# Two-layer trunk of gated feed-forwards and attention mixers with convolution and pooling

A Trainium2 kernel in Tile, and a series of changes to it. Each change is traced through the code, then its result is given.

The kernel carries a 256 × 1024 activation through six phases: four gated feed-forwards, one mixer with attention and a convolution, and one mixer with attention and windowed pooling. Weights arrive by DMA as a list of units in `plan`; ScalarE rounds each to a `hi` part, a subtraction leaves `lo`, and `take()` hands the pairs out in order from four slots per tag. TensorE accumulates the products in PSUM "mm" banks, of which there are four. Transposes and scores use separate tags of two banks each. Dependences follow the order of the code, and the `manual_schedule` around `even_rest` keeps VectorE and TensorE in that order while generators such as `steps` and `conv` interleave their work.

## The inputs

The reference program's inputs, by name, type and shape:

~~~text
x: float32 [1, 256, 1024]
norm_g: float32 [2, 3, 1024]
ffn_w_gate: float32 [2, 2, 1024, 2752]
ffn_w_up: float32 [2, 2, 1024, 2752]
ffn_w_down: float32 [2, 2, 2752, 1024]
ev_w_in: float32 [1, 1024, 1792]
ev_w_out: float32 [1, 1024, 1024]
ev_conv_w: float32 [1, 31, 512]
ev_conv_b: float32 [1, 512]
ev_ln_g: float32 [1, 512]
ev_ln_b: float32 [1, 512]
ev_q_norm_g: float32 [1, 64]
ev_k_norm_g: float32 [1, 64]
ev_sinks: float32 [1, 8]
od_w_in: float32 [1, 1024, 2048]
od_w_out: float32 [1, 1024, 1024]
od_q_norm_g: float32 [1, 64]
od_k_norm_g: float32 [1, 64]
od_pool_w: float32 [1, 4, 128, 128]
od_pool_scale: float32 [1, 512]
~~~

## The kernel

This version passes the check below.

~~~python
from contextlib import ExitStack
from functools import partial
from itertools import islice
import concourse.bass as bass
import concourse.tile as tile
from concourse import mybir
from concourse._compat import with_exitstack
F32 = mybir.dt.float32
F32R = mybir.dt.float32r
I32 = mybir.dt.int32
AF = mybir.ActivationFunctionType
ALU = mybir.AluOpType
AX = mybir.AxisListType
PSUM = bass.MemoryType.PSUM
EPS = 1e-6
NEG = -1e30
LOW = -3.0e38
D = 1024
S = 256
FF = 2752
TAPS = 31
PAD = TAPS - 1
POOLS = (2, 4, 8, 16)
WB = 4
LAG = 2
CUT = 2
PRIO = 400
PADB = 16
@with_exitstack
def tile_trunk(ctx: ExitStack, tc: tile.TileContext, x, norm_g, w_gate, w_up, w_down,
               ev_in, ev_out, conv_w, conv_b, ln_g, ln_b, ev_qg, ev_kg, sinks,
               od_in, od_out, od_qg, od_kg, pool_w, pool_scale,
               c_ident, c_even, c_odd, c_band, out):
    nc = tc.nc
    const = ctx.enter_context(tc.tile_pool(name="const", bufs=1))
    raws = ctx.enter_context(tc.tile_pool(name="raws", bufs=3))
    splits = ctx.enter_context(tc.tile_pool(name="splits", bufs=WB))
    acts = ctx.enter_context(tc.tile_pool(name="acts", bufs=1))
    work = ctx.enter_context(tc.tile_pool(name="work", bufs=1))
    small = ctx.enter_context(tc.tile_pool(name="small", bufs=2))
    psum = ctx.enter_context(tc.tile_pool(name="psum", bufs=1, space=PSUM))
    def slot(name, half="h"):
        return acts.tile([128, 512], F32, name=name, tag="st" + half, bufs=12)
    def bank(name):
        return psum.tile([128, 512], F32, name=name, tag="mm", bufs=4)
    def sbank(name):
        return psum.tile([128, 512], F32, name=name, tag="sc", bufs=2)
    def tbank(name):
        return psum.tile([128, 512], F32, name=name, tag="tr", bufs=2)
    def nat(name):
        return work.tile([128, 512], F32, name=name, tag="nat", bufs=8)
    def sm(name, n):
        return small.tile([128, n], F32, name=name, tag=f"s{n}", bufs=8 if n < 8 else 3)
    ident = const.tile([128, 128], F32, name="ident")
    nc.gpsimd.dma_start(out=ident, in_=c_ident)
    vec_n = nat("vec_n")[:48, 0:128]
    nc.scalar.dma_start(out=vec_n, in_=norm_g.rearrange("l n (c p) -> (l n c) p", p=128))
    xs = [[const.tile([128, 512], F32, name=f"x{t}{d}") for d in range(2)] for t in range(2)]
    for d in range(2):
        for t in range(2):
            nc.sync.dma_start(out=xs[t][d], in_=x[0, t * 128:(t + 1) * 128, d * 512:(d + 1) * 512])
    vec_o = nat("vec_o")[:20, 0:128]
    vec_c = nat("vec_c")[:124, 0:128]
    sink_b = const.tile([128, 8], F32, name="sink_b")
    m_even = const.tile([128, 256], F32, name="m_even")
    m_odd = const.tile([128, 256], F32, name="m_odd")
    pw = const.tile([128, 4, 128], F32, name="pw")
    def columns(src, rows, name):
        ps = tbank("ps_" + name)
        nc.tensor.transpose(ps[:, :rows], src, ident[:rows, :rows])
        dst = const.tile([128, rows], F32, name=name)
        nc.vector.tensor_copy(dst, ps[:, :rows])
        return dst
    g_n = columns(vec_n, 48, "g_n")
    plan = []
    def add_unit(shape, parts):
        plan.append((shape, parts))
    def ffn_units(l, f):
        for fg in range(5):
            for w in (w_gate, w_up):
                for kh in range(2):
                    add_unit((4, 512), [(0, 128, slice(0, 512),
                             w[l, f, kh * 512:(kh + 1) * 512, fg * 512:(fg + 1) * 512])])
        for kh in range(2):
            add_unit((4, 384), [
                (0, 128, slice(192 * i, 192 * i + 192), w[l, f, kh * 512:(kh + 1) * 512, 2560:2752])
                for i, w in enumerate((w_gate, w_up))])
        for d in range(2):
            for fg in range(5):
                add_unit((4, 512), [(0, 128, slice(0, 512),
                         w_down[l, f, fg * 512:(fg + 1) * 512, d * 512:(d + 1) * 512])])
            add_unit((2, 512), [("tail", 0, slice(0, 512), w_down[l, f, 2560:2752, d * 512:(d + 1) * 512])])
    def in_units(w, cuts):
        for cut in cuts:
            for kh in range(2):
                parts, at = [], 0
                for c0, n in cut:
                    parts.append((0, 128, slice(at, at + n), w[0, kh * 512:(kh + 1) * 512, c0:c0 + n]))
                    at += n
                add_unit((4, at), parts)
    def out_units(w, permuted):
        for kh in (1, 0):
            for d in range(2):
                ws = w[0, kh * 512:(kh + 1) * 512, d * 512:(d + 1) * 512]
                if kh and permuted:
                    add_unit((4, 512), [(64 * s, 64 * s + 64, slice(0, 512), ws[s * 256:(s + 1) * 256])
                                        for s in range(2)])
                else:
                    add_unit((4, 512), [(0, 128, slice(0, 512), ws)])
    EV_CUTS = (((512, 256), (0, 256)), ((1024, 512),), ((1536, 256),), ((768, 256), (256, 256)))
    OD_CUTS = (((0, 512),), ((512, 512),), ((1024, 512),), ((1536, 512),))
    ffn_units(0, 0)
    ev0 = len(plan)
    in_units(ev_in, EV_CUTS)
    out_units(ev_out, True)
    ffn_units(0, 1)
    ffn_units(1, 0)
    od0 = len(plan)
    in_units(od_in, OD_CUTS)
    out_units(od_out, False)
    ffn_units(1, 1)
    on_pool = set(range(od0 + 10, od0 + 15))
    ready = []
    cursor = [0]
    def prepare(n):
        while len(ready) < min(n, len(plan)):
            run(unit())
    def unit():
        i = len(ready)
        steps = []
        (kc, cols), parts = plan[i]
        raw = raws.tile([128, 4, 512], F32, name="raw")
        hi = splits.tile([128, 4, 512], F32R, name="hi", tag="hi")
        lo = splits.tile([128, 4, 512], F32R, name="lo", tag="lo")
        tail = parts[0][0] == "tail"
        sub = nc.gpsimd if i in on_pool else nc.vector
        cut = 1 if i < 2 else CUT
        pieces = [(k, k + cut) for k in range(0, kc, cut)]
        if not tail:
            for k0, k1 in [(0, kc)] if i >= 2 else pieces:
                for p0, p1, cs, src in parts:
                    nc.sync.dma_start(out=raw[p0:p1, k0:k1, cs],
                                      in_=src.rearrange("(c p) n -> p c n", p=p1 - p0)[:, k0:k1])
            for k0, k1 in [(0, kc)] if i in on_pool else pieces:
                r, h, o = (w[:, k0:k1, :cols] for w in (raw, hi, lo))
                steps.append(partial(nc.scalar.activation, h, r, AF.Copy))
                steps.append(partial(sub.tensor_tensor, o, r, h.bitcast(F32), op=ALU.subtract))
        else:
            src = parts[0][3]
            nc.sync.dma_start(out=raw[:, 0], in_=src[0:128])
            for p in (0, 64):
                nc.sync.dma_start(out=raw[p:p + 64, 1], in_=src[128:192])
            steps.append(partial(nc.scalar.activation, hi[:, 0:2], raw[:, 0:2], AF.Copy))
            steps.append(partial(sub.tensor_tensor, lo[:, 0:2], raw[:, 0:2], hi[:, 0:2].bitcast(F32),
                                 op=ALU.subtract))
        ready.append((hi, lo))
        return steps
    def take(ahead=WB):
        prepare(cursor[0] + ahead)
        cursor[0] += 1
        return ready[cursor[0] - 1]
    def product(ps, lh, ll, hi, lo, cols, chunks, start, stop):
        for f in products(ps, lh, ll, hi, lo, cols, chunks, start, stop):
            f()
    def products(ps, lh, ll, hi, lo, cols, chunks, start, stop):
        seq = []
        for pn, k in chunks:
            seq += [(lh[:, k], hi[:, k, :cols])]
            if pn == 128:
                seq += [(ll[:, k], hi[:, k, :cols])]
        for pn, k in chunks:
            seq += [(lh[:pn, k], lo[:pn, k, :cols])]
        return [partial(nc.tensor.matmul, ps[:, :cols], a, b, start=start and i == 0, stop=stop and i == len(seq) - 1)
                for i, (a, b) in enumerate(seq)]
    FULL = [(128, k) for k in range(4)]
    def split_tile(*args, **kw):
        pair, steps = split_steps(*args, **kw)
        run(steps)
        return pair
    def split_steps(src, name, gain=None, tag="st", bufs=12):
        steps = []
        hi = acts.tile([128, 4, 128], F32R, name=name + "h", tag=tag + "h", bufs=bufs)
        lo = acts.tile([128, 4, 128], F32R, name=name + "l", tag=tag + "l", bufs=bufs)
        if gain is not None:
            xg = work.tile([128, 4, 128], F32, name="xg", tag="nat", bufs=8)
            steps.append(partial(nc.vector.tensor_tensor, xg, src, gain.unsqueeze(2).to_broadcast([128, 4, 128]),
                                 op=ALU.mult))
            src = xg
        steps.append(partial(nc.scalar.activation, hi, src, AF.Copy))
        steps.append(partial(nc.vector.tensor_tensor, lo, src, hi.bitcast(F32), op=ALU.subtract))
        return (hi, lo), steps
    def transposed(src, n=4, name="pt"):
        ps = tbank(name)
        for j in range(n):
            nc.tensor.transpose(ps[:, j * 128:(j + 1) * 128], src[:, j * 128:(j + 1) * 128], ident)
        return ps.rearrange("p (c q) -> p c q", c=4)
    def inv_sqrt(ss, scale, n, eng=nc.vector):
        v, a, r = sm("nv", n), sm("na", n), sm("nr", n)
        y = small.tile([128, n], I32, name="ny", tag=f"y{n}", bufs=2)
        eng.tensor_scalar(v, ss, scale, EPS, op0=ALU.mult, op1=ALU.add)
        eng.tensor_scalar(y, v.bitcast(I32), -0.5, float(0x5F3759DF), op0=ALU.mult, op1=ALU.add)
        eng.tensor_scalar(v, v, -0.5, None, op0=ALU.mult)
        cur = y.bitcast(F32)
        for i in range(3):
            eng.tensor_tensor(a, cur, cur, op=ALU.mult)
            eng.tensor_tensor(a, a, v, op=ALU.mult)
            if eng is nc.vector:
                eng.scalar_tensor_tensor(r, a, 1.5, cur, op0=ALU.add, op1=ALU.mult)
            else:
                eng.tensor_scalar(a, a, 1.5, None, op0=ALU.add)
                eng.tensor_tensor(r, cur, a, op=ALU.mult)
            cur = r
        return r
    def norm_split(n, t, d, xt):
        ts = slice(t * 128, t * 128 + 128)
        src, gain = transposed(xs[t][d]), g_n[:, n * 8 + 4 * d:n * 8 + 4 * d + 4]
        xg = work.tile([128, 4, 128], F32, name="xg", tag="nat", bufs=8)
        hi, lo = xt[:, 0, :, ts], xt[:, 1, :, ts]
        return [partial(nc.vector.tensor_tensor, xg, src, gain.unsqueeze(2).to_broadcast([128, 4, 128]), op=ALU.mult),
                partial(nc.scalar.activation, hi, xg, AF.Copy),
                partial(nc.vector.tensor_tensor, lo, xg, hi.bitcast(F32), op=ALU.subtract)]
    def norm_square(t, d, ss):
        nc.scalar.activation(nat("junk"), xs[t][d], AF.Square, accum_out=ss[:, 2 * t + d:2 * t + d + 1])
    def rstd_of(ss, eng):
        s2 = sm("s2", 2)
        sv = ss.rearrange("p (t d) -> p t d", d=2)
        eng.tensor_tensor(s2, sv[:, :, 0], sv[:, :, 1], op=ALU.add)
        r = inv_sqrt(s2, 1.0 / D, 2, eng)
        return [r[:, t:t + 1] for t in range(2)]
    class Norm:
        def __init__(self, n):
            self.n, self.ss, self.xt = n, sm("ss", 4), {}
        def steps(self, t, d):
            if d not in self.xt:
                self.xt[d] = acts.tile([128, 2, 4, S], F32R, name="xt", tag="xt", bufs=2)
            return norm_split(self.n, t, d, self.xt[d])
        def part(self, t, d):
            run(self.steps(t, d))
            norm_square(t, d, self.ss)
        def finish(self, eng=nc.gpsimd):
            self.r = rstd_of(self.ss, eng)
        def parities(self):
            ps = tbank("rT")
            for t in range(2):
                nc.tensor.transpose(ps[:, t * 128:t * 128 + 128], self.r[t].to_broadcast([128, 128]), ident)
            rp, junk = sm("rp", 2), nat("junk")
            for r in range(2):
                nc.vector.tensor_tensor_reduce(junk[:, 0:128], ps[:, r:S:2], ident, 1.0, 0.0, ALU.mult, ALU.add,
                                               rp[:, r:r + 1])
            return rp
    HALVES = [slice(t * 128, t * 128 + 128) for t in range(2)]
    PARITY = [slice(r, S, 2) for r in range(2)]
    def projects(xp, cols, tokens=HALVES, ahead=WB):
        ps = [bank(f"pj{t}") for t in range(2)]
        def steps():
            for kh in range(2):
                hi, lo = take(ahead)
                for t in range(2):
                    h, l = (xp.xt[kh][:, i, :, tokens[t]] for i in range(2))
                    yield from products(ps[t], h, l, hi, lo, cols, FULL, kh == 0, kh == 1)
        return ps, steps()
    def project(xp, cols):
        ps, steps = projects(xp, cols)
        run(steps)
        return ps
    def run(steps, n=None):
        if isinstance(steps, list):
            for _ in range(len(steps) if n is None else min(n, len(steps))):
                steps.pop(0)()
        else:
            for f in islice(steps, n):
                f()
    def warm(func, src):
        t = sm("warm", 1)
        nc.scalar.activation(t, src, func)
    def ffn(xp, nxt, then=None):
        hts = [[None, None] for _ in range(6)]
        for fg in range(6):
            n = 512 if fg < 5 else 192
            if fg < 5:
                g = project(xp, 512)
                gs = [g[t] for t in range(2)]
            else:
                g = project(xp, 384)
                gs = [g[t][:, :192] for t in range(2)]
            sg = []
            for t in range(2):
                s = nat("sg")
                nc.scalar.activation(s[:, :n], gs[t], AF.Silu, scale=xp.r[t])
                sg.append(s)
            if fg == 5 and then is not None:
                warm(then, s[:, 0:1])
            us = project(xp, 512) if fg < 5 else [g[t][:, 192:384] for t in range(2)]
            for t in range(2):
                h = nat("h")
                nc.vector.scalar_tensor_tensor(h[:, :n], us[t] if fg == 5 else us[t][:, :], xp.r[t], sg[t][:, :n],
                                               op0=ALU.mult, op1=ALU.mult)
                if fg < 5:
                    hts[fg][t] = split_tile(transposed(h), "ht")
                else:
                    nc.vector.tensor_copy(h[:, 192:256], h[:, 128:192])
                    ps = transposed(h, 2)
                    hi = acts.tile([128, 4, 128], F32R, name="hth", tag="sth", bufs=12)
                    lo = acts.tile([128, 4, 128], F32R, name="htl", tag="stl", bufs=12)
                    nc.scalar.activation(hi[:, 0:1], ps[:, 0:1], AF.Copy)
                    nc.scalar.activation(hi[:64, 1], ps[:64, 1], AF.Copy)
                    nc.scalar.activation(lo[64:, 1], ps[64:, 1], AF.Copy)
                    nc.vector.tensor_tensor(lo[:, 0], ps[:, 0], hi[:, 0].bitcast(F32), op=ALU.subtract)
                    nc.vector.tensor_tensor(hi[64:, 1], ps[64:, 1], lo[64:, 1].bitcast(F32), op=ALU.subtract)
                    hts[fg][t] = (hi, lo)
        for d in range(2):
            ys = [bank(f"y{t}") for t in range(2)]
            for fg in range(6):
                hi, lo = take()
                chunks = FULL if fg < 5 else [(128, 0), (64, 1)]
                for t in range(2):
                    h, l = hts[fg][t]
                    product(ys[t], h, l, hi, lo, 512, chunks, fg == 0, fg == 5)
            for t in range(2):
                with tc.high_priority(offset=PRIO):
                    nc.vector.scalar_tensor_tensor(xs[t][d], ys[t], 0.5, xs[t][d], op0=ALU.mult, op1=ALU.add)
                after(nxt, t, d)
    def after(nxt, t, d):
        with tc.high_priority(offset=PRIO):
            after_(nxt, t, d)
    def after_(nxt, t, d):
        if nxt is None:
            nc.sync.dma_start(out=out[0, t * 128:(t + 1) * 128, d * 512:(d + 1) * 512], in_=xs[t][d])
        else:
            nxt.part(t, d)
            if t == 1 and d == 1:
                nxt.finish(nc.vector if nxt.n == 1 else nc.gpsimd)
    def head_sums(ps, r, heads, ss, name):
        n = heads * 64
        q, sq = nat(name), nat("sq")
        nc.scalar.activation(sq[:, :n], ps[:, :n], AF.Square, scale=r)
        nc.scalar.activation(q[:, :n], ps[:, :n], AF.Copy, scale=r)
        nc.vector.tensor_reduce(ss, sq[:, :n].rearrange("p (h e) -> p h e", e=64), axis=AX.X, op=ALU.add)
        return q
    def head_norm(q, rh, heads, paired=False):
        n = heads * 64
        if not paired:
            v = q[:, :n].rearrange("p (h e) -> p h e", e=64)
            nc.vector.tensor_tensor(v, v, rh.unsqueeze(2).to_broadcast([128, heads, 64]), op=ALU.mult)
            return q
        qn = nat("qn")
        v = q.rearrange("p (s c e) -> p s c e", s=2, e=64)
        w = qn.rearrange("p (c s e) -> p s c e", s=2, e=64)
        for s in range(2):
            nc.vector.tensor_tensor(w[:, s], v[:, s], rh[:, 4 * s:4 * s + 4].unsqueeze(2).to_broadcast([128, 4, 64]),
                                    op=ALU.mult)
        return qn
    def attention(qT, vn, kchunk, vcol, mask, first, fill, last=lambda nm: None):
        nm = work.tile([128, 8, 2], F32, name="nm", tag="nm", bufs=1)
        ls = work.tile([128, 8, 2], F32, name="ls", tag="ls", bufs=1)
        os_ = [bank(f"o{t}") for t in range(2)]
        p, pT = {}, {}
        def scores(i):
            c, s = divmod(i, 2)
            pr, cq = slice(64 * s, 64 * s + 64), slice(c * 128, (c + 1) * 128)
            sc = sbank("sc")
            kk = kchunk(c)[pr]
            nc.tensor.matmul(sc[:, 0:256], qT[1][pr, cq], kk, start=True, stop=True)
            nc.tensor.matmul(sc[:, 256:384], qT[0][pr, cq], kk[:, 0:128], start=True, stop=True)
            p[i] = work.tile([128, 384], F32, name="p", tag="p", bufs=4)
            init = -LOW if first is None else first(c, s)
            for t, ks, m in ((1, slice(0, 256), mask), (0, slice(256, 384), mask[:, 128:256])):
                nc.vector.tensor_tensor_reduce(p[i][:, ks], sc[:, ks], m, -1.0, init, ALU.add, ALU.min,
                                               nm[:, i, t:t + 1])
            for t, ks in ((1, slice(0, 256)), (0, slice(256, 384))):
                nc.scalar.activation(p[i][:, ks], p[i][:, ks], AF.Exp, bias=nm[:, i, t:t + 1], scale=-1.0,
                                     accum_out=ls[:, i, t:t + 1])
        def turn(i):
            ps = tbank("pp")
            for j in range(3):
                nc.tensor.transpose(ps[:, j * 128:(j + 1) * 128], p[i][:, j * 128:(j + 1) * 128], ident)
            pT[i] = work.tile([128, 3, 128], F32, name="pT", tag="pT", bufs=3)
            nc.scalar.activation(pT[i], ps[:, 0:384].rearrange("p (c q) -> p c q", c=3), AF.Copy)
        def values(i):
            oc, vc = slice(64 * i, 64 * i + 64), vcol(*divmod(i, 2))
            nc.tensor.matmul(os_[1][:, oc], pT[i][:, 0], vn[0][:, vc], start=True, stop=False)
            nc.tensor.matmul(os_[1][:, oc], pT[i][:, 1], vn[1][:, vc], start=False, stop=True)
            nc.tensor.matmul(os_[0][:, oc], pT[i][:, 2], vn[0][:, vc], start=True, stop=True)
        for i in range(8 + LAG + 1):
            if i < 8:
                scores(i)
            if 0 <= i - LAG < 8:
                turn(i - LAG)
            if 0 <= i - LAG - 1 < 8:
                values(i - LAG - 1)
            fill(i)
            if i == 7:
                last(nm)
        return os_, nm, ls
    def attention_out(os_, ls, fill=lambda t: None, first=lambda: None):
        rl = work.tile([128, 8, 2], F32, name="rl", tag="rl", bufs=1)
        nc.vector.reciprocal(rl, ls)
        on = []
        for t in range(2):
            on.append(nat("on"))
            nc.vector.tensor_tensor(on[t].rearrange("p (h e) -> p h e", e=64),
                                    os_[t].rearrange("p (h e) -> p h e", e=64),
                                    rl[:, :, t:t + 1].to_broadcast([128, 8, 64]), op=ALU.mult)
        first()
        pts = [transposed(on[t]) for t in range(2)]
        res = []
        for t in range(2):
            fill(t)
            res.append(split_tile(pts[t], "ot"))
        return res
    def mixer_banks():
        return [[bank(f"m{t}{d}") for d in range(2)] for t in range(2)]
    def mixer_first(ys, src, ahead=WB):
        for d in range(2):
            hi, lo = take(ahead)
            for t in range(2):
                yield from products(ys[t][d], *src[t], hi, lo, 512, FULL, True, False)
    def mixer_last(ys, src, nxt):
        n = 4 // len(src[0])
        todo = []
        for d in range(2):
            hi, lo = take(WB - 1)
            for t in range(2):
                for j, (h, l) in enumerate(src[t]):
                    ks = slice(n * j, n * j + n)
                    product(ys[t][d], h, l, hi[:, ks], lo[:, ks], 512, FULL[:n], False, j == len(src[t]) - 1)
                run(todo)
                nc.vector.tensor_tensor(xs[t][d], ys[t][d], xs[t][d], op=ALU.add)
                todo.append(partial(after, nxt, t, d))
            prepare(cursor[0] + WB - 1)
        return todo
    def q_to_T(qn, gain, dst):
        nc.scalar.activation(dst.rearrange("p (c q) -> p c q", c=4), transposed(qn, 4, "pq"), AF.Copy, scale=gain)
    def k_to_T(kn, gain, n, dst, t):
        ps = transposed(kn, n, "pk")
        for j in range((n + 1) // 2):
            m = min(2, n)
            nc.scalar.activation(dst[j].rearrange("p (c t q) -> p c t q", c=2, t=2)[:, :m, t],
                                 ps[:, 2 * j:2 * j + m], AF.Copy, scale=gain)
    def even_mixer(xp, nxt):
        gv = project(xp, 512)
        with tc.manual_schedule(engines={mybir.EngineType.DVE, mybir.EngineType.PE}):
            todo = even_rest(xp, nxt, gv)
        run(todo)
    def even_rest(xp, nxt, gv):
        uT = [slot("uT") for _ in range(2)]
        vT = [slot("vT", "l").rearrange("p (g q) -> p g q", g=2) for _ in range(2)]
        for c in range(2):
            nc.gpsimd.memset(uT[c][:, 0:PAD], 0.0)
            nc.gpsimd.memset(vT[c][:, :, 0:PADB], 0.0)
        wT = []
        for g in range(4):
            for h in range(4):
                w = slot("wT", "hl"[h % 2]).rearrange("p (j c) -> p j c", c=64)
                nc.gpsimd.tensor_tensor(w, eye2.unsqueeze(1).to_broadcast([128, 8, 64]),
                                        taps2[:, g, 8 * h:8 * h + 8].unsqueeze(2).to_broadcast([128, 8, 64]), op=ALU.mult)
                wT.append(w)
        acc = [work.tile([128, S], F32, name=f"acc{c}", tag=f"acc{c}", bufs=1) for c in range(2)]
        def dve_tap(c, k):
            w = cw[:, k * 4 + c:k * 4 + c + 1]
            src = uT[c][:, k:k + S]
            if k:
                nc.vector.scalar_tensor_tensor(acc[c], src, w, acc[c], op0=ALU.mult, op1=ALU.add)
            else:
                nc.vector.tensor_scalar(acc[c], src, w, vo[:, c:c + 1], op0=ALU.mult, op1=ALU.add)
        def pe_conv():
            pc.append(bank("pc"))
            for g in range(4):
                for q in range(16):
                    w = wT[4 * g + q // 4][:, 2 * (q % 4):2 * (q % 4) + 2].rearrange("p i c -> p (i c)")
                    yield partial(nc.tensor.matmul, pc[0][:, g * 128:(g + 1) * 128], w,
                                  vT[g // 2][:, g % 2, q + 1:q + 129], start=q == 0, stop=q == 15)
        pc = []
        cv = work.tile([128, 4, 128], F32, name="cv", tag="cv", bufs=1)
        taps = [partial(dve_tap, c, k) for k in range(TAPS) for c in range(2)]
        conv = pe_conv()
        def gated(ps, r, dst):
            sg = nat("sg")
            nc.scalar.activation(sg[:, :256], ps[:, 0:256], AF.Sigmoid, scale=r)
            v = [w.rearrange("p (g c) -> p g c", c=64) for w in (ps[:, 256:], sg[:, :256])]
            nc.vector.scalar_tensor_tensor(dst, v[0], r, v[1], op0=ALU.mult, op1=ALU.mult)
        u = [nat("u") for t in range(2)]
        for t in range(2):
            gated(gv[t], xp.r[t], u[t][:, :256].rearrange("p (g c) -> p g c", c=64))
        qps, steps = projects(xp, 512)
        for t in range(2):
            run(steps, 9)
            pt = transposed(u[t], 2)
            for c in range(2):
                nc.scalar.activation(uT[c][:, PAD + t * 128:PAD + (t + 1) * 128], pt[:, c], AF.Copy)
        run(steps, 6)
        rp = xp.parities()
        run(taps, 4)
        run(steps)
        run(taps, 6)
        hs = work.tile([128, 20], F32, name="hs", tag="hs", bufs=1)
        kps, steps = projects(xp, 256)
        run(steps, 24)
        qns = [head_sums(qps[t], xp.r[t], 8, hs[:, 8 * t:8 * t + 8], "q") for t in range(2)]
        run(steps)
        run(taps, 2)
        gv, steps = projects(xp, 512, PARITY, WB - 1)
        run(steps, 8)
        kns = [head_sums(kps[t], xp.r[t], 2, hs[:, 16 + 2 * t:18 + 2 * t], "k") for t in range(2)]
        vn = []
        for t in range(2):
            v = work.tile([128, 512], F32, name="vn", tag="vn", bufs=2)
            nc.scalar.activation(v[:, :128], kps[t][:, 128:256], AF.Copy, scale=xp.r[t])
            vn.append(v)
        rh = inv_sqrt(hs, 1.0 / 64, 20)
        kT = work.tile([128, 512], F32, name="kT0", tag="kT0", bufs=1)
        qT = [slot("qT", "l") for t in range(2)]
        kns = [head_norm(kns[t], rh[:, 16 + 2 * t:18 + 2 * t], 2) for t in range(2)]
        qns = [head_norm(qns[t], rh[:, 8 * t:8 * t + 8], 8, paired=True) for t in range(2)]
        run(steps, 32)
        run(taps, 6)
        for t in range(2):
            k_to_T(kns[t], vo[:, 17:18], 1, [kT], t)
        run(steps, 2)
        for t in range(2):
            q_to_T(qns[t], gq_e, qT[t])
        run(steps)
        u2 = nat("u2").rearrange("p (g r c) -> p g r c", g=4, r=2)
        def fill(i):
            if i == 0:
                for r in range(2):
                    gated(gv[r], rp[:, r:r + 1], u2[:, :, r])
            elif i == 2:
                pt = transposed(u2.rearrange("p g r c -> p (g r c)"))
                for j in range(2):
                    nc.scalar.activation(vT[j][:, :, PADB:PADB + 128], pt[:, 2 * j:2 * j + 2], AF.Copy)
            elif i > 2:
                run(conv, 6)
            run(taps, 5)
            if i in (3, 6):
                prepare(cursor[0] + WB - 2 + i // 3)
        es = work.tile([128, 8, 2], F32, name="es", tag="es", bufs=1)
        def sink_terms(nm):
            nc.vector.tensor_tensor(es.rearrange("p (c s) t -> p c s t", s=2),
                                    sink_b.rearrange("p (s c) -> p c s", s=2).unsqueeze(3).to_broadcast([128, 4, 2, 2]),
                                    nm.rearrange("p (c s) t -> p c s t", s=2), op=ALU.add)
        os_, nm, ls = attention(qT, vn, lambda c: kT[:, 0:256], lambda c, s: slice(64 * s, 64 * s + 64), m_even,
                                lambda c, s: sink_n[:, 4 * s + c:4 * s + c + 1], fill, sink_terms)
        nc.scalar.activation(es, es, AF.Exp)
        warm(AF.Silu, es[:, 0, 0:1])
        nc.vector.tensor_tensor(ls, ls, es, op=ALU.add)
        run(taps)
        o = attention_out(os_, ls, lambda t: run(conv, 4), lambda: run(conv, 8))
        run(conv)
        for g in range(4):
            nc.scalar.activation(cv[:, g], pc[0][:, g * 128:(g + 1) * 128], AF.Identity, bias=bias2[:, g:g + 1])
        ys = mixer_banks()
        steps = mixer_first(ys, o, WB - 1)
        run(steps, 4)
        cps = [sbank("cn") for j in range(2)]
        for r in range(2):
            for c in range(2):
                nc.tensor.transpose(cps[0][:, r * 256 + c * 128:r * 256 + (c + 1) * 128], acc[c][:, PARITY[r]], ident)
        back = cps[1].rearrange("p (i g c) -> p g i c", i=2, g=4)
        for g in range(4):
            nc.tensor.transpose(back[:, g], cv[:, g], ident)
        of = [[cps[0][:, r * 256:(r + 1) * 256], cps[1][:, (1 - r) * 256:(2 - r) * 256]] for r in range(2)]
        st, mv = sm("st", 24), sm("mv", 4)
        for r in range(2):
            for j in range(2):
                nc.vector.bn_stats(st[:, 12 * r + 6 * j:12 * r + 6 * j + 6], of[r][j])
            nc.vector.bn_aggr(mv[:, 2 * r:2 * r + 2], st[:, 12 * r:12 * r + 12])
        r_ = inv_sqrt(mv.rearrange("p (t m) -> p t m", m=2)[:, :, 1], 1.0, 2)
        yn = [nat("yn") for r in range(2)]
        for j in range(2):
            for r in range(2):
                nc.vector.tensor_scalar(yn[r][:, j * 256:(j + 1) * 256], of[r][j], mv[:, 2 * r:2 * r + 1], r_[:, r:r + 1],
                                        op0=ALU.subtract, op1=ALU.mult)
        run(steps, 24)
        us = [[], []]
        for j in range(2):
            ps = tbank("yt")
            for c in range(2):
                for r in range(2):
                    nc.tensor.transpose(ps[:, c * 256 + r * 128:c * 256 + r * 128 + 128],
                                        yn[r][:, (2 * j + c) * 128:(2 * j + c + 1) * 128], ident)
            ua = work.tile([128, 2, S], F32, name="ua", tag="nat", bufs=8)
            for c in range(2):
                k = 2 * j + c
                nc.scalar.activation(ua[:, c].rearrange("p (b r) -> p r b", r=2),
                                     ps[:, c * 256:(c + 1) * 256].rearrange("p (r b) -> p r b", r=2),
                                     AF.Silu, scale=vo[:, 4 + k:5 + k], bias=vo[:, 8 + k:9 + k])
            hi, lo = (acts.tile([128, 2, S], F32R, name="ut" + n, tag="st" + n, bufs=12) for n in "hl")
            nc.scalar.activation(hi, ua, AF.Copy)
            nc.vector.tensor_tensor(lo, ua, hi.bitcast(F32), op=ALU.subtract)
            for t in range(2):
                us[t].append([w[:, :, HALVES[t]] for w in (hi, lo)])
            run(steps, 6)
        prepare(ev0 + 13)
        run(steps)
        return mixer_last(ys, us, nxt)
    def odd_mixer(xp, nxt):
        qT, kT = [slot("qT") for t in range(2)], [slot("kT", "l") for j in range(2)]
        band = [slot("band", "hl"[gi % 2])[:, 0:384] for gi in range(4)]
        for gi in range(4):
            nc.gpsimd.dma_start(out=band[gi], in_=c_band[:, gi])
        qk = []
        for name in "qk":
            ps = project(xp, 512)
            ss = work.tile([128, 16], F32, name="hs" + name, tag="hs" + name, bufs=1)
            ns = [head_sums(ps[t], xp.r[t], 8, ss[:, 8 * t:8 * t + 8], name) for t in range(2)]
            rh = inv_sqrt(ss, 1.0 / 64, 16, nc.gpsimd)
            qk.append([head_norm(ns[t], rh[:, 8 * t:8 * t + 8], 8) for t in range(2)])
        for t in range(2):
            q_to_T(qk[0][t], gq_o, qT[t])
        for t in range(2):
            k_to_T(qk[1][t], vo[:, 19:20], 4, kT, t)
        vps = project(xp, 512)
        vn = []
        for t in range(2):
            v = work.tile([128, 512], F32, name="vn", tag="vn", bufs=2)
            nc.scalar.activation(v, vps[t], AF.Copy, scale=xp.r[t])
            vn.append(v)
        ups, steps = projects(xp, 512)
        os_, nm, ls = attention(qT, vn, lambda c: kT[c // 2][:, (c % 2) * 256:(c % 2) * 256 + 256],
                                lambda c, s: slice((2 * c + s) * 64, (2 * c + s) * 64 + 64), m_odd, None,
                                lambda i: run(steps, 6))
        run(steps)
        un = []
        for t in range(2):
            u = nat("un")
            nc.scalar.activation(u, ups[t], AF.Copy, scale=xp.r[t])
            un.append(u)
        us = [[acts.tile([128, 4, 128], F32R, name=f"pu{t}{i}", tag="sth" if i == 0 else "stl", bufs=12)
               for i in range(2)] for t in range(2)]
        for gi in range(4):
            gs = slice(gi * 128, (gi + 1) * 128)
            ps = sbank("pp")
            nc.tensor.matmul(ps[:, 0:256], un[0][:, gs], band[gi][:, 0:256], start=True, stop=False)
            nc.tensor.matmul(ps[:, 128:256], un[1][:, gs], band[gi][:, 256:384], start=False, stop=True)
            pl = work.tile([128, 256], F32, name="pl", tag="pl", bufs=2)
            nc.scalar.activation(pl, ps[:, 0:256], AF.Copy)
            p2 = sbank("p2")
            nc.tensor.matmul(p2[:, 0:256], pw[:, gi], pl, start=True, stop=True)
            sc = vo[:, 12 + gi:13 + gi]
            for t in range(2):
                h, l = us[t]
                src = p2[:, t * 128:(t + 1) * 128]
                nc.scalar.activation(h[:, gi], src, AF.Copy, scale=sc)
                nc.vector.scalar_tensor_tensor(l[:, gi], src, sc, h[:, gi].bitcast(F32), op0=ALU.mult,
                                               op1=ALU.subtract)
        o = attention_out(os_, ls)
        ys = mixer_banks()
        run(mixer_first(ys, us))
        run(mixer_last(ys, [[p] for p in o], nxt))
    n0 = Norm(0)
    with tc.manual_schedule(engines={mybir.EngineType.DVE, mybir.EngineType.Activation}):
        warm(AF.Silu, ident[:, 0:1])
        units = [unit(), unit()]
        xp = [n0.steps(t, 0) for t in range(2)]
        for i in range(3):
            run(xp[0], 1)
            run(xp[1], 1)
        run(units[0], 4)
        xp = [n0.steps(t, 1) for t in range(2)]
        for t in range(2):
            run(xp[t], 1)
            run(units[0], 2)
        for i in range(2):
            for t in range(2):
                run(xp[t], 1)
        run(units[1])
        for d in range(2):
            for t in range(2):
                norm_square(t, d, n0.ss)
        n0.finish(nc.vector)
    q = nc.gpsimd
    for i, v in enumerate((conv_b, ln_g, ln_b, pool_scale)):
        q.dma_start(out=vec_o[4 * i:4 * i + 4, :], in_=v[0].rearrange("(c p) -> c p", p=128))
    for i, v in enumerate((ev_qg, ev_kg, od_qg, od_kg)):
        for h in range(2):
            q.dma_start(out=vec_o[16 + i:17 + i, h * 64:(h + 1) * 64], in_=v)
    q.dma_start(out=vec_c, in_=conv_w[0].rearrange("k (c p) -> (k c) p", p=128))
    q.dma_start(out=sink_b, in_=sinks.to_broadcast([128, 8]))
    nc.sync.dma_start(out=m_even, in_=c_even)
    nc.sync.dma_start(out=m_odd, in_=c_odd)
    nc.sync.dma_start(out=pw, in_=pool_w[0].rearrange("g i o -> i g o"))
    vo = columns(vec_o, 20, "vo")
    cw = columns(vec_c, 124, "cw")
    sink_n = const.tile([128, 8], F32, name="sink_n")
    nc.vector.tensor_scalar(sink_n, sink_b, -1.0, None, op0=ALU.mult)
    gq_e = const.tile([128, 1], F32, name="gq_e")
    gq_o = const.tile([128, 1], F32, name="gq_o")
    nc.vector.tensor_scalar(gq_e, vo[:, 16:17], 0.125, None, op0=ALU.mult)
    nc.vector.tensor_scalar(gq_o, vo[:, 18:19], 0.125, None, op0=ALU.mult)
    eye2 = const.tile([128, 64], F32, name="eye2")
    nc.vector.tensor_tensor(eye2, ident[:, 0:64], ident[:, 64:128], op=ALU.add)
    taps2 = const.tile([128, 4, 32], F32, name="taps2")
    bias2 = const.tile([128, 4], F32, name="bias2")
    nc.vector.memset(taps2, 0.0)
    for g in range(4):
        rows, c = slice(g % 2 * 64, g % 2 * 64 + 64), 2 + g // 2
        for r in range(2):
            to = slice(r * 64, r * 64 + 64)
            nc.vector.tensor_copy(taps2[to, g, 1 - r:32 - r], cw[rows].rearrange("p (k c) -> p k c", c=4)[:, :, c])
            nc.vector.tensor_copy(bias2[to, g:g + 1], vo[rows, c:c + 1])
    phases = [(0, partial(ffn, then=AF.Sigmoid)), (1, even_mixer), (2, ffn), (3, partial(ffn, then=AF.Exp)), (4, odd_mixer),
              (5, ffn)]
    cur = n0
    for n, f in phases:
        nxt = Norm(n + 1) if n < 5 else None
        f(cur, nxt)
        cur = nxt
def _constants():
    import numpy as np
    qi = np.arange(128)[:, None]
    kj = np.arange(256)[None, :]
    dist = qi + 128 - kj
    even = np.where((dist >= 0) & (dist <= 127), 0.0, NEG).astype(np.float32)
    count = (((dist >= 0) & (dist <= 128)).astype(np.int64) + ((dist >= 0) & (dist % 4 == 0))
             + ((dist >= 0) & (dist % 16 == 0)))
    odd = np.where(count > 0, np.log(np.maximum(count, 1)), NEG).astype(np.float32)
    band = np.zeros((128, 4, 384), np.float32)
    s = np.arange(128)[:, None]
    for i, w in enumerate(POOLS):
        t = np.arange(256)[None, :]
        d = t - s
        b = np.where((d >= 0) & (d < w), 1.0 / np.minimum(t + 1, w), 0.0) - (d == 0)
        band[:, i, :256] = b
        d = np.arange(128)[None, :] - s
        band[:, i, 256:] = np.where((d >= 0) & (d < w), 1.0 / w, 0.0) - (d == 0)
    return {"ident": np.eye(128, dtype=np.float32), "even": even, "odd": odd, "band": band}
_INS = ["x", "norm_g", "ffn_w_gate", "ffn_w_up", "ffn_w_down", "ev_w_in", "ev_w_out", "ev_conv_w", "ev_conv_b",
        "ev_ln_g", "ev_ln_b", "ev_q_norm_g", "ev_k_norm_g", "ev_sinks", "od_w_in", "od_w_out", "od_q_norm_g",
        "od_k_norm_g", "od_pool_w", "od_pool_scale"]
_OUTS = [((1, 256, 1024), "float32")]
def kernel(**inputs):
    import numpy as _np
    import concourse.bacc as _bacc
    import concourse.tile as _tile
    from concourse import mybir as _mybir
    from concourse.bass_utils import run_bass_kernel_spmd as _run
    nc = _bacc.Bacc("TRN2", target_bir_lowering=False, num_devices=1)
    arrays, args = {}, []
    given = [(name, inputs[name]) for name in _INS] + list(_constants().items())
    for name, a in given:
        a = _np.ascontiguousarray(a)
        arrays[f"in_{name}_dram"] = a
        args.append(nc.dram_tensor(f"in_{name}_dram", a.shape, _mybir.dt.from_np(a.dtype), kind="ExternalInput").ap())
    for i, (shape, dtype) in enumerate(_OUTS):
        dt = _mybir.dt.from_np(_np.dtype(dtype))
        args.append(nc.dram_tensor(f"out_{i}_dram", shape, dt, kind="ExternalOutput").ap())
    with _tile.TileContext(nc, schedule_with_timeline_sim=True) as tc:
        tile_trunk(tc, *args)
    r = _run(nc, [arrays], core_ids=[0])
    got = tuple(r.results[0][f"out_{i}_dram"] for i in range(len(_OUTS)))
    return got[0]
~~~

## The check

Each version is built for the chip and then run in the instruction-level simulator with its race detector on. The run must end, and the outputs must be finite and agree with the reference within bounds. A version can fail by a data race (a PSUM bank conflict among them), a semaphore race, a deadlock, NaN or inf, wrong values, a read of memory that it has not written, or a refusal by the build. The simulator fills memory that was never written with NaN and refuses most reads of bytes that still belong to an earlier tile. Tile gives a tile its slot at its first write; tiles of one tag take their slots in the order in which the code first writes them, while other ready work may be reordered; a deadlock over slots is found when the kernel is built.

## Change 1, to the kernel above

~~~diff
--- before.py
+++ after.py
@@ -245,16 +245,16 @@
                 nc.tensor.transpose(ps[:, t * 128:t * 128 + 128], self.r[t].to_broadcast([128, 128]), ident)
             rp, junk = sm("rp", 2), nat("junk")
             for r in range(2):
-                nc.vector.tensor_tensor_reduce(junk[:, 0:128], ps[:, r:S:2], ident, 1.0, 0.0, ALU.mult, ALU.add,
-                                               rp[:, r:r + 1])
+                nc.vector.tensor_tensor(junk[:, 0:128], ps[:, r:S:2], ident, op=ALU.mult)
+                nc.vector.tensor_reduce(rp[:, r:r + 1], junk[:, 0:128], axis=AX.X, op=ALU.add)
             return rp
     HALVES = [slice(t * 128, t * 128 + 128) for t in range(2)]
     PARITY = [slice(r, S, 2) for r in range(2)]
-    def projects(xp, cols, tokens=HALVES, ahead=WB):
+    def projects(xp, cols, tokens=HALVES):
         ps = [bank(f"pj{t}") for t in range(2)]
         def steps():
             for kh in range(2):
-                hi, lo = take(ahead)
+                hi, lo = take()
                 for t in range(2):
                     h, l = (xp.xt[kh][:, i, :, tokens[t]] for i in range(2))
                     yield from products(ps[t], h, l, hi, lo, cols, FULL, kh == 0, kh == 1)
@@ -410,9 +410,9 @@
         return res
     def mixer_banks():
         return [[bank(f"m{t}{d}") for d in range(2)] for t in range(2)]
-    def mixer_first(ys, src, ahead=WB):
+    def mixer_first(ys, src):
         for d in range(2):
-            hi, lo = take(ahead)
+            hi, lo = take()
             for t in range(2):
                 yield from products(ys[t][d], *src[t], hi, lo, 512, FULL, True, False)
     def mixer_last(ys, src, nxt):
@@ -464,13 +464,15 @@
             else:
                 nc.vector.tensor_scalar(acc[c], src, w, vo[:, c:c + 1], op0=ALU.mult, op1=ALU.add)
         def pe_conv():
-            pc.append(bank("pc"))
+            pc = bank("pc")
             for g in range(4):
                 for q in range(16):
                     w = wT[4 * g + q // 4][:, 2 * (q % 4):2 * (q % 4) + 2].rearrange("p i c -> p (i c)")
-                    yield partial(nc.tensor.matmul, pc[0][:, g * 128:(g + 1) * 128], w,
+                    yield partial(nc.tensor.matmul, pc[:, g * 128:(g + 1) * 128], w,
                                   vT[g // 2][:, g % 2, q + 1:q + 129], start=q == 0, stop=q == 15)
-        pc = []
+            for g in range(4):
+                yield partial(nc.scalar.activation, cv[:, g], pc[:, g * 128:(g + 1) * 128], AF.Identity,
+                              bias=bias2[:, g:g + 1])
         cv = work.tile([128, 4, 128], F32, name="cv", tag="cv", bufs=1)
         taps = [partial(dve_tap, c, k) for k in range(TAPS) for c in range(2)]
         conv = pe_conv()
@@ -489,7 +491,6 @@
             for c in range(2):
                 nc.scalar.activation(uT[c][:, PAD + t * 128:PAD + (t + 1) * 128], pt[:, c], AF.Copy)
         run(steps, 6)
-        rp = xp.parities()
         run(taps, 4)
         run(steps)
         run(taps, 6)
@@ -499,7 +500,7 @@
         qns = [head_sums(qps[t], xp.r[t], 8, hs[:, 8 * t:8 * t + 8], "q") for t in range(2)]
         run(steps)
         run(taps, 2)
-        gv, steps = projects(xp, 512, PARITY, WB - 1)
+        gv, steps = projects(xp, 512, PARITY)
         run(steps, 8)
         kns = [head_sums(kps[t], xp.r[t], 2, hs[:, 16 + 2 * t:18 + 2 * t], "k") for t in range(2)]
         vn = []
@@ -512,11 +513,12 @@
         qT = [slot("qT", "l") for t in range(2)]
         kns = [head_norm(kns[t], rh[:, 16 + 2 * t:18 + 2 * t], 2) for t in range(2)]
         qns = [head_norm(qns[t], rh[:, 8 * t:8 * t + 8], 8, paired=True) for t in range(2)]
-        run(steps, 32)
+        run(steps, 16)
+        rp = xp.parities()
         run(taps, 6)
+        run(steps, 12)
         for t in range(2):
             k_to_T(kns[t], vo[:, 17:18], 1, [kT], t)
-        run(steps, 2)
         for t in range(2):
             q_to_T(qns[t], gq_e, qT[t])
         run(steps)
@@ -530,10 +532,8 @@
                 for j in range(2):
                     nc.scalar.activation(vT[j][:, :, PADB:PADB + 128], pt[:, 2 * j:2 * j + 2], AF.Copy)
             elif i > 2:
-                run(conv, 6)
+                run(conv, 7)
             run(taps, 5)
-            if i in (3, 6):
-                prepare(cursor[0] + WB - 2 + i // 3)
         es = work.tile([128, 8, 2], F32, name="es", tag="es", bufs=1)
         def sink_terms(nm):
             nc.vector.tensor_tensor(es.rearrange("p (c s) t -> p c s t", s=2),
@@ -544,13 +544,10 @@
         nc.scalar.activation(es, es, AF.Exp)
         warm(AF.Silu, es[:, 0, 0:1])
         nc.vector.tensor_tensor(ls, ls, es, op=ALU.add)
+        o = attention_out(os_, ls, first=lambda: run(conv))
         run(taps)
-        o = attention_out(os_, ls, lambda t: run(conv, 4), lambda: run(conv, 8))
-        run(conv)
-        for g in range(4):
-            nc.scalar.activation(cv[:, g], pc[0][:, g * 128:(g + 1) * 128], AF.Identity, bias=bias2[:, g:g + 1])
         ys = mixer_banks()
-        steps = mixer_first(ys, o, WB - 1)
+        steps = mixer_first(ys, o)
         run(steps, 4)
         cps = [sbank("cn") for j in range(2)]
         for r in range(2):
@@ -571,7 +568,7 @@
             for r in range(2):
                 nc.vector.tensor_scalar(yn[r][:, j * 256:(j + 1) * 256], of[r][j], mv[:, 2 * r:2 * r + 1], r_[:, r:r + 1],
                                         op0=ALU.subtract, op1=ALU.mult)
-        run(steps, 24)
+        run(steps, 28)
         us = [[], []]
         for j in range(2):
             ps = tbank("yt")
@@ -591,7 +588,6 @@
             for t in range(2):
                 us[t].append([w[:, :, HALVES[t]] for w in (hi, lo)])
             run(steps, 6)
-        prepare(ev0 + 13)
         run(steps)
         return mixer_last(ys, us, nxt)
     def odd_mixer(xp, nxt):
~~~

The change rewrites the reduction in `parities` as two instructions and moves its call, drops the `ahead` arguments and extra `prepare` calls, and issues the `cv` activations from `pe_conv`. Two things are to be checked: whether each `hi`/`lo` slot refilled by `take()` has its earlier matmuls ahead on PE, and whether `pc` is read into `cv` before the `mixer_banks` tiles need its bank.

With `ahead=WB`, `take()` calls `prepare(cursor[0] + ahead)` before moving the cursor, so taking unit c splits units up to c+3. Tags `hi` and `lo` have four slots each, so unit c+3 needs the slots of unit c-1. A generator yields 24 matmuls per unit and takes its second unit on pull 25. The pulls are 8, 16, 12 and the rest for `gv`, and 4, 28, 6, 6 and the rest for `mixer_first`; `run(steps)` drains each generator before the next one takes. Every refill therefore waits on matmuls that already stand ahead on PE.

`conv` now yields 64 matmuls and four activations, 68 steps. `fill` runs seven for each `i` from 3 to 10, which is 56, and `first=lambda: run(conv)` runs the last 12: eight matmuls and the four reads of `pc` into `cv`. `attention_out` has read `os_` before `first()`. Only afterwards does `mixer_first` write the `mixer_banks` tiles, so all four "mm" banks can be released to them. `rp` is written after 24 `gv` matmuls, before `fill(0)` reads it.

Verdict: it passes the check.

Result: the version passed the check.

## Change 2, to the kernel above

~~~diff
--- before.py
+++ after.py
@@ -367,6 +367,7 @@
             for t, ks, m in ((1, slice(0, 256), mask), (0, slice(256, 384), mask[:, 128:256])):
                 nc.vector.tensor_tensor_reduce(p[i][:, ks], sc[:, ks], m, -1.0, init, ALU.add, ALU.min,
                                                nm[:, i, t:t + 1])
+        def exps(i):
             for t, ks in ((1, slice(0, 256)), (0, slice(256, 384))):
                 nc.scalar.activation(p[i][:, ks], p[i][:, ks], AF.Exp, bias=nm[:, i, t:t + 1], scale=-1.0,
                                      accum_out=ls[:, i, t:t + 1])
@@ -388,6 +389,8 @@
                 turn(i - LAG)
             if 0 <= i - LAG - 1 < 8:
                 values(i - LAG - 1)
+            if i < 8:
+                exps(i)
             fill(i)
             if i == 7:
                 last(nm)
~~~

The change moves the Exp activations out of `scores` into a function `exps`, called in iterations 0 to 7 after `turn` and `values` and before `fill`. Two things are to be checked: whether `exps(i)` rewrites `p[i]` before `turn(i)` transposes it and before its slot is reused, and whether all of `ls` is written before `attention` returns it.

`scores(i)` writes all 384 columns of `p[i]` with two `tensor_tensor_reduce` calls, and `exps(i)` rewrites the same columns later in the same iteration. The loop calls `turn(i - LAG)` with `LAG = 2`, so the transposes of `p[i]` come in iteration i+2 and depend on both activations. Tag "p" has four slots: `scores(i)` needs the slot of `p[i-4]`, whose last reader, `turn(i-4)`, stands in iteration i-2. The Exp results precede the transposes, and each slot wait points backwards in the code.

`ls` has 8 × 2 columns. `exps(i)` runs under `if i < 8` and fills both columns of row `i` through `accum_out=ls[:, i, t:t + 1]`, so all 16 are issued by iteration 7, while the loop goes on to 10. Its bias `nm[:, i, t:t + 1]` comes from the reductions earlier in the same iteration. `last(nm)` does not read `ls`: in the even mixer it is `sink_terms`, which reads `nm` and `sink_b`. The first readers of `ls`, `nc.vector.tensor_tensor(ls, ls, es, op=ALU.add)` and `nc.vector.reciprocal(rl, ls)`, follow the return of `attention`.

Verdict: it passes the check.

Result: the version passed the check.

## Change 3, on top of change 1

~~~diff
--- before.py
+++ after.py
@@ -531,8 +531,8 @@
                 pt = transposed(u2.rearrange("p g r c -> p (g r c)"))
                 for j in range(2):
                     nc.scalar.activation(vT[j][:, :, PADB:PADB + 128], pt[:, 2 * j:2 * j + 2], AF.Copy)
-            elif i > 2:
-                run(conv, 7)
+            elif i < 10:
+                run(conv, 6)
             run(taps, 5)
         es = work.tile([128, 8, 2], F32, name="es", tag="es", bufs=1)
         def sink_terms(nm):
~~~

The change alters the last branch of `fill` so that six steps of `conv` run at `i == 1` and from `i == 3` to `i == 9`. Two things are to be checked: whether `pc` finds a free "mm" bank at its first write, given the order of `gv` and `os_`, and whether every column of `vT` that a `conv` matmul reads has been written earlier in the code.

At `i == 1` the "mm" tiles in use are the `kps` and `gv` pairs. `kps` was last read by `head_sums` and the copy into `vn`, and `gv` by `gated` in `fill(0)`, so all four banks can be released. `os_` is first written by `values(0)` at `i == 3`; `pc`, written before it, takes one bank and leaves three. The bank order holds.

`vT` gets its data in two places: `nc.gpsimd.memset(vT[c][:, :, 0:PADB], 0.0)` writes columns 0 to 15, and the activations in the `elif i == 2` branch write columns 16 to 143. The new branch `elif i < 10` is also true at `i == 1`, where it issues the first six matmuls, g = 0 and q = 0 to 5. They read `vT[0][:, 0, q + 1:q + 129]`, columns 1 to 128 for q = 0 and up to 133 for q = 5.

From column 16 on, nothing has written this tile. Its slot, tag "stl", still holds bytes of an earlier feed-forward `htl` tile there, so the first matmul reads that tile's data.

Verdict: it reads memory that it has not written, or goes out of bounds.

Result: the version read memory that it had not written, or went out of bounds.

~~~text
RuntimeError: Attempt to read data for sbuf tensor vT_1650 (id: 229) accessed memory that's potentially conflicting with
  - htl_403 (line 183, id: 70)
~~~
